# A change to a kernel

A Trainium2 kernel in Tile. Each change is traced through the code before it is run; then its result is given, and at the end why.

## The inputs

From the reference program:

~~~python
D_MODEL = 2048
BATCH = 1
SEQ = 256
DEPTH = 1
NSA_HEADS = 8
NSA_KV_HEADS = 2
NSA_GROUP = NSA_HEADS // NSA_KV_HEADS
HEAD_DIM = 128
NSA_DIM = NSA_HEADS * HEAD_DIM
NSA_KV_DIM = NSA_KV_HEADS * HEAD_DIM
CMP_BLOCK = 32
CMP_STRIDE = 16
SEL_BLOCK = 64
SEL_TOPK = 16
WINDOW = 512
WIN_Q_BLOCK = 128
SEL_Q_BLOCK = 64
ROPE_THETA = 10000.0
FORCE_SCORE = 1e9
DN_HEADS = 8
DN_HEAD_DIM = 128
DN_DIM = DN_HEADS * DN_HEAD_DIM
DN_CHUNK = 64
CONV_K = 4
D_FF = -(-(8 * D_MODEL) // (3 * 256)) * 256
NORM_EPS = 1e-6
NEG_INF = -1e30
IN_SPLITS = (NSA_DIM, 6 * NSA_KV_DIM, 3 * NSA_HEADS, 3 * DN_DIM, DN_DIM, DN_HEADS, DN_HEADS, 2 * D_MODEL)
N_IN = sum(IN_SPLITS)
kernel_name = 'hybrid_nsa_gdn_block'
_drawn_inputs = setup_inputs
def setup_inputs(seed: int = 0) -> dict:
    key = jax.random.key(seed)
    ks = jax.random.split(key, 24)
    def nrm(k, shape, fan_in):
        return jax.random.normal(k, shape, jnp.float32) * fan_in ** -0.5
    def gain(k, shape):
        return 1.0 + 0.02 * jax.random.normal(k, shape, jnp.float32)
    dt = jnp.exp(jax.random.uniform(ks[5], (DEPTH, DN_HEADS), jnp.float32, math.log(1e-3), math.log(1e-1)))
    return {
        'x': jax.random.normal(ks[0], (BATCH, SEQ, D_MODEL), jnp.float32),
        'norm1_w': gain(ks[1], (DEPTH, D_MODEL)),
        'w_in': nrm(ks[2], (DEPTH, D_MODEL, N_IN), D_MODEL),
        'conv_w': nrm(ks[3], (DEPTH, CONV_K, 1, 3 * DN_DIM), CONV_K),
        'a_log': jnp.log(jax.random.uniform(ks[4], (DEPTH, DN_HEADS), jnp.float32, 1.0, 16.0)),
        'dt_bias': dt + jnp.log(-jnp.expm1(-dt)),
        'dn_norm_w': gain(ks[6], (DEPTH, DN_HEAD_DIM)),
        'cmp_pe_k': 0.02 * jax.random.normal(ks[7], (DEPTH, CMP_BLOCK, HEAD_DIM), jnp.float32),
        'cmp_w1_k': nrm(ks[8], (DEPTH, CMP_BLOCK * HEAD_DIM, HEAD_DIM), CMP_BLOCK * HEAD_DIM),
        'cmp_w2_k': nrm(ks[9], (DEPTH, HEAD_DIM, HEAD_DIM), HEAD_DIM),
        'cmp_pe_v': 0.02 * jax.random.normal(ks[10], (DEPTH, CMP_BLOCK, HEAD_DIM), jnp.float32),
        'cmp_w1_v': nrm(ks[11], (DEPTH, CMP_BLOCK * HEAD_DIM, HEAD_DIM), CMP_BLOCK * HEAD_DIM),
        'cmp_w2_v': nrm(ks[12], (DEPTH, HEAD_DIM, HEAD_DIM), HEAD_DIM),
        'w_up_nsa': nrm(ks[13], (DEPTH, NSA_DIM, D_MODEL), NSA_DIM),
        'w_up_dn': nrm(ks[14], (DEPTH, DN_DIM, D_MODEL), DN_DIM),
        'w_o': nrm(ks[15], (DEPTH, D_MODEL, D_MODEL), D_MODEL),
        'norm2_w': gain(ks[16], (DEPTH, D_MODEL)),
        'w_ffn_gate': nrm(ks[17], (DEPTH, D_MODEL, D_FF), D_MODEL),
        'w_ffn_up': nrm(ks[18], (DEPTH, D_MODEL, D_FF), D_MODEL),
        'w_ffn_down': nrm(ks[19], (DEPTH, D_FF, D_MODEL), D_FF),
        'norm_f_w': gain(ks[20], (D_MODEL,)),
    }
def setup_inputs(seed=0):
    import zlib
    import numpy as np
    out = dict(_drawn_inputs(seed))
    spreads = {}
    factors = {'norm1_w': 4.38,
     'dn_norm_w': 8.0,
     'cmp_pe_k': 64.0,
     'cmp_pe_v': 64.0,
     'norm2_w': 13.811,
     'norm_f_w': 8.253}
    for name, (base, spread) in spreads.items():
        noise = np.random.default_rng([zlib.crc32(name.encode()), seed]).standard_normal(out[name].shape)
        drawn = base * np.exp(spread * noise) if base else spread * noise
        out[name] = __import__('jax').numpy.asarray(drawn.astype(out[name].dtype))
    for name, factor in factors.items():
        out[name] = (out[name] * factor).astype(out[name].dtype)
    return out
~~~

## The kernel

This version passes the check below. Parts that the changes do not touch are left out, as marked.

~~~python
import math
from contextlib import ExitStack
import concourse.bass as bass
import concourse.tile as tile
from concourse import mybir
F32 = mybir.dt.float32
F32R = mybir.dt.float32r
I32 = mybir.dt.int32
AF = mybir.ActivationFunctionType
OP = mybir.AluOpType
AX = mybir.AxisListType
P = 128
D = 2048
S = 256
# ... lines 15 to 20 stand in the diff
NEG = -1e30
SCALE = 128 ** -0.5
ZAB_W = [354, 354, 356]
CONSTS = [("ident", 128), ("utri", 128), ("offmask", 128), ("cm", 128), ("sel", 60), ("cmpm", 30),
          ("anyv", 2), ("rc", 256), ("rs", 256)]
SMALLS = [("cw", 96), ("n2", 16), ("pek", 32), ("pev", 32), ("w2k", 128), ("w2v", 128),
          ("dnw", 128), ("alog", 8), ("dtb", 8)]
def offsets(table):
    o, d = 0, {}
    for n, w in table:
        d[n] = (o, w)
        o += w
    return d, o
class Arena:
    def __init__(self):
        self.segs = {}
    def add(self, name, t, n):
        self.segs[name] = (t, [(0, n)])
    def idle(self, name, n):
        return self.segs[name][1] == [(0, n)]
    def drop(self, name, n):
        t, free = self.segs.pop(name)
        assert free == [(0, n)], (name, free)
    def alloc(self, shape, segs="m", p=P):
        n = math.prod(shape)
        n = (n + 7) // 8 * 8
        for s in segs:
            if s not in self.segs:
                continue
            t, free = self.segs[s]
            for i, (o, m) in enumerate(free):
                if m >= n:
                    free[i:i + 1] = [(o + n, m - n)] if m > n else []
                    return Buf(self, s, o, n, t[:p, o:o + math.prod(shape)], shape)
        raise MemoryError(f"arena: {shape} {n}: {[(k, v[1]) for k, v in self.segs.items()]}")
class Buf:
    def __init__(self, arena, seg, o, n, ap, shape):
        self.arena, self.seg, self.o, self.n = arena, seg, o, n
        if len(shape) == 2:
            ap = ap.rearrange("p (a b) -> p a b", b=shape[1])
        elif len(shape) == 3:
            ap = ap.rearrange("p (a b c) -> p a b c", b=shape[1], c=shape[2])
# ... lines 63 to 65 left out
    def free(self):
        f = self.arena.segs[self.seg][1]
        f.append((self.o, self.n))
# ... lines 69 to 75 left out
class Kern:
# ... lines 77 to 80 left out
    def nm(self, s):
        self.uid += 1
        return f"{s}{self.uid}"
    def add(self, gen, lane=0):
        self.lanes[lane].append(gen)
    def pump(self):
        for q in self.lanes:
            while q:
                try:
                    next(q[0])
                    break
                except StopIteration:
                    q.pop(0)
    def drain(self):
        while any(self.lanes):
            self.pump()
    def load(self, src, w, nk=4, parts=None):
        nc = self.nc
        raw = self.wp.tile([P, 2048], F32, tag="raw", bufs=3, name=self.nm("raw"))
        rv = raw[:, :nk * w].rearrange("p (k n) -> p k n", n=w)
        if parts:
            for i, (k0, k1) in enumerate(parts):
                self.on_load(k0, k1)
                (nc.scalar if i < 2 else nc.sync).dma_start(rv[:, k0:k1, :], src[:, k0:k1, :])
        else:
            nc.sync.dma_start(rv, src)
        return rv
    def split_one(self, rv, w, h, ahead):
        nc = self.nc
        hi = self.wp.tile([P, 1024], F32R, tag="hi", bufs=self.NH, name=self.nm("hi"))
        lo = self.wp.tile([P, 1088], F32R, tag="lo", bufs=self.NH, name=self.nm("lo"))
        hv = hi[:, :2 * w].rearrange("p (k n) -> p k n", n=w)
        lv = lo[:, :2 * w].rearrange("p (k n) -> p k n", n=w)
        with self.tc.high_priority(offset=self.HP):
            for k in range(2):
                self.pin(nc.scalar.activation(hv[:, k, :], rv[:, 2 * h + k, :], AF.Copy))
                ahead(2 * h + k)
                self.pin(nc.vector.tensor_tensor(lv[:, k, :], rv[:, 2 * h + k, :], hv[:, k, :].bitcast(F32), op=OP.subtract))
        return hv, lv
    def split(self, rv, w, h, o=0):
        nc = self.nc
        m = rv.shape[1] // 2
        hi = self.wp.tile([P, 1024], F32R, tag="hi", bufs=self.NH, name=self.nm("hi"))
        lo = self.wp.tile([P, 1088], F32R, tag="lo", bufs=self.NH, name=self.nm("lo"))
        hv = hi[:, :m * w].rearrange("p (k n) -> p k n", n=w)
        lv = lo[:, o:o + m * w].rearrange("p (k n) -> p k n", n=w)
        with self.tc.high_priority(offset=self.HP):
            nc.scalar.activation(hv, rv[:, m * h:m * h + m, :], AF.Copy)
            nc.vector.tensor_tensor(lv, rv[:, m * h:m * h + m, :], hv.bitcast(F32), op=OP.subtract)
        return hv, lv
    def group(self, srcs, acts, w=512, t_outer=False):
        if t_outer:
            ps = [self.aux("mm")[:], self.aux("mm")[:]]
        else:
            bank = self.pmain.tile([P, 2, 512], F32, tag="mm", name=self.nm("mm"))
            ps = [bank[:, t, :] for t in range(2)]
        n = len(srcs)
        tail = []
        for c, src in enumerate(srcs):
            rv = self.load(src, w)
            for h in range(2):
                hv, lv = self.split(rv, w, h)
                parts = []
                for k in range(2):
                    i = c * 4 + h * 2 + k
                    parts.append((w, acts(i), hv, lv, k, i == 0, i == 4 * n - 1))
                if t_outer and 2 * c + h >= 2 * n - 3:
                    tail += parts
                else:
                    for part in parts:
                        for t in range(2):
                            self.nat_mm(ps[t], t, *part)
                self.pump()
        for t in range(2):
            for part in tail:
                self.nat_mm(ps[t], t, *part)
        return ps
    def pair(self, srcs, acts, ws, first):
        bank = self.pmain.tile([P, 2, 512], F32, tag="mm", name=self.nm("mm"))
        ps = [[self.aux("mm")[:], self.aux("mm")[:]], [bank[:, t, :] for t in range(2)]]
        n = len(srcs[0])
        for c in range(n):
            for g in range(2):
                w, lead = ws[g], c == 0 and g == 0
                rv = self.load(srcs[g][c], w, parts=[(0, 1), (1, 2), (2, 4)] if lead else None)
                if g == (c == 0) and c + 1 < n:
                    first.load(c + 1)
                for h in range(2):
                    if lead:
                        hv, lv = self.split_one(rv, w, h, first.prep0)
                    else:
                        if g == 0:
                            first.prep(c, h)
                        hv, lv = self.split(rv, w, h)
                    for k in range(2):
                        i = c * 4 + h * 2 + k
                        for t in range(2):
                            self.nat_mm(ps[g][t], t, w, acts(i), hv, lv, k, i == 0, i == 4 * n - 1)
                    self.pump()
        return ps
    def group_t(self, srcs, acts, out=None):
        nc = self.nc
        ps = self.pmain.tile([P, 2, 512], F32, tag="mm", name=self.nm("mm"))[:, :, 0:256]
        n = len(srcs)
        for c, src in enumerate(srcs):
            rv = self.load(src, 256, nk=8)
            for h in range(2):
                hv, lv = self.split(rv, 256, h, 16 * self.nudge)
                self.nudge = False
                for p in range(3):
                    for k in range(4):
                        a = acts(c * 8 + h * 4 + k)
                        for f in range(2):
                            nc.tensor.matmul(ps[:, f], (hv, hv, lv)[p][:, k, f * P:f * P + P], a[:, p % 2, :],
                                             start=c + h + p + k == 0, stop=c == n - 1 and h + p + k == 6,
                                             skip_group_check=True)
                self.pump()
        if out is None:
            return ps
        nc.scalar.activation(out, ps, AF.Copy)
        return out
    def four(self, pool, tag, name, room, o):
        t = pool.tile([P, 4 * 2048 + room], F32R, tag=tag, name=name)
        return [t[:, o + 2048 * i:o + 2048 * (i + 1)].rearrange("p (l k n) -> p l k n", l=2, k=4) for i in range(4)]
    def hilo(self, out, v):
        self.hilo2(out[:, 0], out[:, 1], v)
    def hilo2(self, hi, lo, v):
        self.pin(self.nc.scalar.activation(hi, v, AF.Copy))
        self.nc.vector.tensor_tensor(lo, v, hi.bitcast(F32), op=OP.subtract)
    def nat_mm(self, ps, t, w, a, hv, lv, k, begin, last):
        nc = self.nc
        o = ps[:, :w]
        sl = slice(t * P, (t + 1) * P)
        nc.tensor.matmul(o, a[:, 0, sl], hv[:, k, :], start=begin, stop=False)
        nc.tensor.matmul(o, a[:, 0, sl], lv[:, k, :], start=False, stop=False)
        nc.tensor.matmul(o, a[:, 1, sl], hv[:, k, :], start=False, stop=last)
    def small(self, shape, name, dt=F32, bufs=None):
        kw = {} if bufs is None else dict(tag=name, bufs=bufs)
        tl = self.sp.tile([P] + list(shape), dt, name=self.nm(name), **kw)
        return tl
    def rsqrt(self, v, shape, tag):
        nc = self.nc
        y = self.small(shape, tag + "_y", bufs=2)
        u = self.small(shape, tag + "_u", bufs=2)
        nc.vector.tensor_scalar(y[:].bitcast(I32), v.bitcast(I32), -0.5, float(0x5F3759DF), op0=OP.mult, op1=OP.add)
        for _ in range(3):
# ... lines 227 to 230 left out
    def pin(self, ins):
        return self.tc.keep_in_program_order(ins)
    def aux(self, name="aux"):
        return self.paux.tile([P, 512], F32, tag="aux", bufs=3, name=self.nm(name))
    @staticmethod
    def v4(bank, b=128):
        return bank[:, :].rearrange("p (a b) -> p a b", b=b)
    def bc(self, col, n):
        a = col.shape[1]
        return col.unsqueeze(2).to_broadcast([P, a, n])
    def dn_small(self, ab):
        nc, V = self.nc, self.nc.vector
# ... lines 243 to 245 left out
        T = lambda n: self.small(sh, n)
        x, ax, e, den, s, z, q, r, g = [T("dn" + c) for c in "xaedszqrg"]
        eb = T("eb")
        nc.scalar.activation(eb[:], b, AF.Exp, scale=-1.0)
        V.tensor_scalar(eb[:], eb[:], 1.0, None, op0=OP.add)
        self.beta = T("beta")
        V.reciprocal(self.beta[:], eb[:])
        nega = self.small([8], "nega")
# ... lines 254 to 256 left out
        nc.scalar.activation(e[:], ax[:], AF.Exp, scale=-1.0)
        V.tensor_scalar(den[:], e[:], 2.0, None, op0=OP.add)
        V.reciprocal(den[:], den[:])
# ... lines 260 to 269 left out
        for _ in range(5):
            yield
        bank = self.aux("gcb")
        self.pin(nc.tensor.matmul(bank[:, :16], self.cs["utri"], g[:].rearrange("p a b -> p (a b)"), start=True, stop=True))
# ... lines 274 to 276 left out
        gbank = self.aux("gcT")
        nc.tensor.matmul(gbank[:16, :128], g[:].rearrange("p a b -> p (a b)"), self.cs["utri"], start=True, stop=True)
# ... lines 279 to 286 left out
        self.kd = self.small([8], "kd")
        self.brk = T("brk")
        yield
        for _ in range(3):
# ... lines 291 to 299 left out
        for _ in range(6):
            yield
        order = [(t, hg) for t in range(2) for hg in range(2)]
# ... lines 303 to 321 left out
        V = self.nc.vector
# ... lines 323 to 328 left out
        nc, V = self.nc, self.nc.vector
# ... lines 330 to 342 left out
        nc, V = self.nc, self.nc.vector
# ... lines 344 to 371 left out
        for _ in range(3):
# ... lines 373 to 385 left out
    def solve(self):
        nc, V = self.nc, self.nc.vector
# ... lines 388 to 391 left out
        bank = self.aux("bT")
# ... lines 393 to 396 left out
        for blk in range(4):
# ... lines 398 to 404 left out
        for b in range(4):
            sl = slice(32 * b, 32 * b + 32)
            nc.gpsimd.dma_start(scr[b].rearrange("h j i -> j h i"), self.MT[sl, :, sl])
        nc.gpsimd.dma_start(Lb[:64], scr[:].rearrange("b h j i -> (b h) j i"))
        self.D = ar.alloc([16, 128], "wm")
# ... lines 410 to 430 left out
        for b, sl in enumerate(diag):
            nc.gpsimd.dma_start(self.D[sl, :, sl], scrT[16 * b:16 * b + 16].rearrange("h i c -> i h c"))
        for _ in range(2):
# ... lines 434 to 436 left out
        for b, sl in enumerate(diag):
# ... lines 438 to 441 left out
        for _ in range(6):
            yield
    def prep_v(self, pre, cT, hg):
        nc, V = self.nc, self.nc.vector
        yield from self.conv_taps(pre, cT, 16 + hg * 4)
        for _ in range(2):
# ... lines 448 to 461 left out
        nc, V = self.nc, self.nc.vector
# ... lines 463 to 479 left out
        for _ in range(3):
# ... lines 481 to 490 left out
        for _ in range(2):
            yield
    def dn_main(self):
        nc, V = self.nc, self.nc.vector
# ... lines 495 to 537 left out
        def mm(lhs, rhs, name):
# ... lines 539 to 545 left out
        vn, St, o, tmp = {}, {}, {}, {}
# ... lines 547 to 610 left out
        nc, V = self.nc, self.nc.vector
# ... lines 612 to 626 left out
        nc, V = self.nc, self.nc.vector
        hs = slice(hg * 4, hg * 4 + 4)
        bank = self.aux("oT")
# ... lines 630 to 637 left out
        nc.scalar.activation(oh, bv, AF.Copy, scale=self.dnwc[:])
        V.scalar_tensor_tensor(ol, bv, self.dnwc[:], oh.bitcast(F32), op0=OP.mult, op1=OP.subtract)
        o.free()
    def rope(self, x):
        V = self.nc.vector
        t = self.ar.alloc([2, 256], "my")
        lo, hi = slice(0, 64), slice(64, 128)
        c, s = (self.cs[n].unsqueeze(1).to_broadcast([P, 2, 256]) for n in ("rc", "rs"))
        self.pin(V.tensor_tensor(t[lo], x[hi], s[hi], op=OP.mult))
        self.pin(V.tensor_tensor(t[hi], x[lo], s[lo], op=OP.mult))
        yield
        self.pin(V.tensor_tensor(x.ap, x.ap, c, op=OP.mult))
        self.pin(V.tensor_tensor(x.ap, x.ap, t.ap, op=OP.add))
        t.free()
        yield
    def nsa_kv(self):
        nc, V = self.nc, self.nc.vector
# ... lines 655 to 658 left out
        zt = self.xy.tile([P, ZW], F32R, tag="z", name="zkh")
# ... lines 660 to 685 left out
        for kind in range(2):
            bank = self.paux.tile([P, 512], F32, tag="acc", bufs=1, name=self.nm("hid"))
            for u in range(2):
                rv = self.load(self.t["w1"][kind * 2 + u], 512)
                for h in range(2):
                    hv, lv = self.split(rv, 512, h)
                    for k in range(2):
                        for q in range(2):
                            p = u * 8 + h * 4 + k * 2 + q
                            lhs = KH[:, kind, p:p + 67 * 16 + 1:16]
                            cs = slice(q * 256, q * 256 + 256)
# ... lines 697 to 719 left out
            if kind == 0:
                nc.tensor.matmul(bank[:, :30], self.sm["w2k"], y[:], start=True, stop=True)
                bv = bank[:, :30].rearrange("p (h c) -> p h c", h=2)
                hi, lo = zk[:, 0, :, 256:271], zk[:, 1, :, 256:271]
# ... lines 724 to 736 left out
    def nsa_q(self):
        nc, V = self.nc, self.nc.vector
# ... lines 739 to 792 left out
        def cmp_softmax(t, kvh):
            s = sc[t, kvh]
            sv = s[:, :, 0:15]
# ... lines 796 to 804 left out
            hi = pw[:, :, 0:64].rearrange("p j (a n) -> p j a n", a=2)[:, :, :, 0:15]
# ... lines 806 to 808 left out
        def cmp_transp(t, kvh):
            sc.pop((t, kvh))
            bank = self.aux("pct")
            for j in range(4):
                self.pin(nc.tensor.transpose(bank[:96, j * 128:j * 128 + 128], self.pw[kvh][:, j, :].bitcast(F32), self.cs["ident"]))
            V.tensor_copy(self.pT[kvh][:96], bank[:96, :])
        def transp(t, h, s):
            nb = t + 1
            bank = self.aux("pt")
            bv = self.v4(bank)
            for br in range(2):
                for kb in range(nb):
                    nc.tensor.transpose(bv[:, br * nb + kb, :], s[:, br, kb * P:(kb + 1) * P], self.cs["ident"])
            pt = ar.alloc([2 * nb, 128])
            nc.scalar.activation(pt.ap, bv[:, 0:2 * nb, :], AF.Copy)
            s.free()
            return pt
        def values(t, h, pt):
            kvh, nb, j = h // 4, t + 1, h % 4
            if j == 0:
                self.ob = self.paux.tile([P, 512], F32, tag="acc", bufs=1, name=self.nm("oacc"))
# ... lines 830 to 836 left out
        def cmp_values(t, kvh):
            ov = self.v4(self.ob)
            nc.tensor.matmul(self.ob[:], self.vcs[:96, kvh * 128:kvh * 128 + 128], self.pT[kvh][:96], start=False, stop=True, skip_group_check=True)
            if self.onsa is None:
                self.ar.drop("x", 4096)
                self.onsa = self.xy.tile([P, XW[0]], F32R, tag="x", name="onsa")[:, 48:].rearrange("p (l k n) -> p l k n", l=2, k=8)
            oh = self.onsa[:, 0, kvh * 4:kvh * 4 + 4, t * P:(t + 1) * P]
            ol = self.onsa[:, 1, kvh * 4:kvh * 4 + 4, t * P:(t + 1) * P]
            nc.scalar.activation(oh, ov, AF.Copy)
            V.tensor_tensor(ol, ov, oh.bitcast(F32), op=OP.subtract)
        heads = [(t, h) for t in range(2) for h in range(8)]
        ss, pts = {}, {}
        for i in range(len(heads) + 5):
# ... lines 850 to 868 left out
            for _ in range(2):
# ... lines 870 to 872 left out
    def build(self):
        ctx, tc, nc, t = self.ctx, self.tc, self.nc, self.t
        V = nc.vector
        self.NH = 3
        self.nudge = False
        self.HP = 600
        self.wp = ctx.enter_context(tc.tile_pool(name="wp", bufs=3))
        self.cp = ctx.enter_context(tc.tile_pool(name="cp", bufs=1))
        self.sp = ctx.enter_context(tc.tile_pool(name="sp", bufs=1))
        self.hp = ctx.enter_context(tc.tile_pool(name="hp", bufs=1))
        self.xy = ctx.enter_context(tc.tile_pool(name="xy", bufs=1))
        self.dram = ctx.enter_context(tc.tile_pool(name="dram", bufs=1, space=bass.MemoryType.DRAM))
        self.pmain = ctx.enter_context(tc.tile_pool(name="pmain", bufs=2, space=bass.MemoryType.PSUM))
        self.paux = ctx.enter_context(tc.tile_pool(name="paux", bufs=1, space=bass.MemoryType.PSUM))
# ... lines 887 to 890 left out
        self.cs = {n: ct[:, o:o + w] for n, (o, w) in co.items()}
# ... lines 892 to 895 left out
        nc.scalar.activation(warm[:], self.ones[:], AF.Copy)
        n1 = self.cp.tile([P, 16], F32, name="n1t")
        nc.sync.dma_start(n1[:], t["n1"])
        idle = self.aux("idle")
        for _ in range(9):
            self.pin(nc.tensor.matmul(idle[:, :128], self.ones[:, 0:1].to_broadcast([P, P]), self.ones[:, 1:2].to_broadcast([P, P]), start=True, stop=True))
        actx = ExitStack()
        MAIN = 12288
        ap_ = actx.enter_context(tc.tile_pool(name="arena", bufs=1))
        self.ar = Arena()
        main = ap_.tile([P, MAIN], F32, name="main")
        xs = self.xy.tile([P, XW[0]], F32, tag="x", name="xs")
        ys = self.xy.tile([P, XW[1]], F32, tag="y", name="ys")
        self.ar.add("m", main, MAIN)
        self.ar.add("x", xs, 4096)
        self.ar.add("y", ys, 4096)
        zs_ = self.xy.tile([P, ZW], F32, tag="z", name="zsg")
        ws_ = self.xy.tile([P, 4096], F32, tag="w", name="wsg")
        self.ar.add("z", zs_, ZW)
# ... lines 915 to 918 left out
        self.cq = self.small([2, 8], "cq")
# ... lines 920 to 922 left out
        hh = self.four(self.hp, "a", "hh", 16, 0)
        class First:
            def load(_, c):
                if c:
                    nc.sync.dma_start(xT[:, 4 * c:4 * c + 4, :], t["xT"][:, 4 * c:4 * c + 4, :])
            def part(_, k0, k1):
                nc.sync.dma_start(xT[:, k0:k1, :], t["xT"][:, k0:k1, :])
            def prep0(_, k):
                nw, hi, lo = n1[:, k:k + 1], hh[0][:, 0, k, :], hh[0][:, 1, k, :]
                self.pin(V.tensor_scalar(hi, xT[:, k, :], nw, None, op0=OP.mult))
                self.pin(V.scalar_tensor_tensor(lo, xT[:, k, :], nw, hi.bitcast(F32), op0=OP.mult, op1=OP.subtract))
            def prep(_, c, h):
                with tc.high_priority(offset=self.HP):
                    for k in (2 * h, 2 * h + 1):
                        kt = 4 * c + k
                        nw = n1[:, kt:kt + 1]
                        nc.scalar.activation(hh[c][:, 0, k, :], xT[:, kt, :], AF.Copy, scale=nw)
                        V.scalar_tensor_tensor(hh[c][:, 1, k, :], xT[:, kt, :], nw, hh[c][:, 0, k, :].bitcast(F32), op0=OP.mult, op1=OP.subtract)
        first = First()
        self.on_load = first.part
        hact = lambda k: hh[k // 4][:, :, k % 4, :]
        def norm_factor(ss, name):
            v = self.small([2], name + "v")
            V.tensor_scalar(v[:], ss, 1.0 / D, EPS, op0=OP.mult, op1=OP.add)
            r = self.rsqrt(v[:], [2], name)
            return r
        def row_bcast(r, name):
            bank = self.aux(name)
            for tt in range(2):
                self.pin(nc.tensor.matmul(bank[:, tt * P:(tt + 1) * P], r[:, tt:tt + 1].to_broadcast([P, P]), self.cs["ident"], start=True, stop=True))
# ... lines 953 to 956 left out
        ab = self.small([2, 16], "ab")
        self.gat = self.small([2, 24], "gat")
        rstd1 = self.small([2], "rstd1")
        def evac_zab(g, ps):
# ... lines 961 to 963 left out
            for tt in range(2):
                if g == 0:
                    V.tensor_scalar(ab[:, tt, :], ps[tt][:, 0:16], rstd1[:, tt:tt + 1], None, op0=OP.mult)
                    V.tensor_scalar(self.gat[:, tt, :], ps[tt][:, 16:40], rstd1[:, tt:tt + 1], None, op0=OP.mult)
                nc.scalar.activation(self.zs[:, tt, z0:z0 + w - o], ps[tt][:, o:w], AF.Silu, scale=rstd1[:, tt:tt + 1])
        def squares():
            for c in range(4):
                for _ in range(3):
                    yield
                if c == 2:
                    self.pin(nc.sync.dma_start(ct[:], t["consts"]))
                    self.pin(nc.sync.dma_start(st[:], t["smalls"]))
                self.pin(nc.scalar.activation(sq[:, c], xT[:, 4 * c:4 * c + 4, :], AF.Square))
                if c:
                    V.tensor_tensor(sq[:, 0], sq[:, 0], sq[:, c], op=OP.add)
        def rms1(ps):
            s1 = sq[:, 1, 0, :]
            V.tensor_reduce(s1, sq[:, 0].rearrange("p k n -> p n k"), axis=AX.X, op=OP.add)
            bank = self.aux("ssx")
            for tt in range(2):
                self.pin(nc.tensor.matmul(bank[:, tt:tt + 1], s1[:, tt * P:(tt + 1) * P], self.ones[:, 0:1], start=True, stop=True))
# ... lines 985 to 988 left out
            evac_zab(0, ps[0])
            yield
            evac_zab(1, ps[1])
# ... lines 992 to 996 left out
        ps = self.pair(zab[:2], hact, ZAB_W, first)
        self.add(rms1(ps))
        ps = self.group(zab[2], hact, ZAB_W[2])
        evac_zab(2, ps)
# ... lines 1001 to 1012 left out
        for n in ("rc", "rs"):
            V.tensor_tensor(self.cs[n], self.cs[n], self.R[:], op=OP.mult)
# ... lines 1015 to 1020 left out
        ps = self.group([t["nsav"][c] for c in range(4)], hact)
        self.vn = [self.ar.alloc([512]) for _ in range(2)]
        for tt in range(2):
            nc.scalar.activation(self.vn[tt].ap, ps[tt], AF.Copy, scale=rstd1[:, tt:tt + 1])
# ... lines 1025 to 1028 left out
        for g in range(16):
# ... lines 1030 to 1032 left out
            mg.append(m)
        self.drain()
        dact = lambda k: self.odn[:, :, k, :]
        nact = lambda k: self.onsa[:, :, k, :]
        for g in range(8):
            for m in (mg[g], mg[8 + g]):
                self.pin(nc.scalar.activation(m.ap, m.ap, AF.Sigmoid))
# ... lines 1040 to 1042 left out
        xa = self.four(self.hp, "a", "xa", 16, 16)
        xh = lambda g: xa[g // 2][:, :, g % 2 * 2:g % 2 * 2 + 2, :]
        for g in range(8):
# ... lines 1046 to 1049 left out
            if g:
                self.hilo(xh(g - 1), mg[7 + g].ap)
        self.hilo(xh(7), mg[15].ap)
        mact = lambda k: xa[k // 4][:, :, k % 4, :]
        actx.close()
        pb = ctx.enter_context(tc.tile_pool(name="pb", bufs=1, reuse_waits="tile"))
        x1 = []
        x1t = self.xy.tile([P, 2, D], F32, tag="w", name="x1t")
        for tt in range(2):
            xt = x1t[:, tt, :]
            nc.scalar.dma_start(xt, t["x"][:, tt, :])
            x1.append(xt)
        hh = self.four(pb, "h2", "h2", 48, 48)
        ss2 = self.small([2, 4], "ss2")
        for g in range(4):
            ps = self.group([t["wo"][g * 4 + c] for c in range(4)], mact)
            cs = slice(g * 512, g * 512 + 512)
            for tt in range(2):
                V.tensor_tensor(x1[tt][:, cs], ps[tt], x1[tt][:, cs], op=OP.add)
                junk = pb.tile([P, 512], F32, tag="tmp", bufs=4, name=self.nm("junk"))
                nc.scalar.activation(junk[:], x1[tt][:, cs], AF.Square, accum_out=ss2[:, tt, g:g + 1])
                bank = self.aux("x1T")
                bv = self.v4(bank)
                for j in range(4):
                    nc.tensor.transpose(bv[:, j, :], x1[tt][:, g * 512 + j * P:g * 512 + (j + 1) * P], self.cs["ident"])
                xw = pb.tile([P, 4, 128], F32, tag="tmp", bufs=4, name=self.nm("xw"))
                V.tensor_tensor(xw[:], bv, self.bc(self.sm["n2"][:, 4 * g:4 * g + 4], 128), op=OP.mult)
                self.hilo(hh[g][:, :, :, tt * P:(tt + 1) * P], xw[:])
        sst = self.small([2], "sst")
        V.tensor_reduce(sst[:], ss2[:], axis=AX.X, op=OP.add)
        r2 = norm_factor(sst[:], "r2")
        def bcast2():
            for _ in range(3):
                yield
            R2 = row_bcast(r2, "R2")
            self.nudge = True
# ... lines 1086 to 1164 stand in the diff
    ident = np.eye(P, dtype=f)
    utri = (i[:, None] <= i[None, :]).astype(f)
    offmask = (i[:, None] // 32 < i[None, :] // 32).astype(f)
    cm = np.where(i[None, :] <= i[:, None], 0.0, NEG).astype(f)
    sel = np.zeros((P, 2, 2, 15), f)
    for q in range(2):
        for h in range(2):
            for c in range(15):
                for l in range(2):
                    sel[l * 32 + h * 16 + c + q, q, h, c] = 1.0
                    sel[64 + l * 2 + q, q, h, c] = 1.0
    sel = sel.reshape(P, 60)
    tok = i[:, None, None] + P * np.arange(2)[None, :, None]
    end = np.arange(15)[None, None, :] * 16 + 31
    cmpm = np.where(end <= tok, 0.0, NEG).astype(f).reshape(P, 30)
    anyv = (tok[:, :, 0] >= 31).astype(f)
    inv = f(1.0) / (10000.0 ** (np.arange(0, P, 2) / P)).astype(f)
    ang = (np.arange(S, dtype=f)[:, None] * inv[None, :]).astype(f)
    cos, sin = np.cos(ang).astype(f), np.sin(ang).astype(f)
    rc = np.concatenate([cos, cos], axis=1).T
    rs = np.concatenate([sin, -sin], axis=1).T
    d = dict(ident=ident, utri=utri, offmask=offmask, cm=cm, sel=sel, cmpm=cmpm, anyv=anyv, rc=rc, rs=rs)
    return np.ascontiguousarray(np.concatenate([d[n] for n, _ in CONSTS], axis=1))
def pack(inp):
    import numpy as np
    C = np.ascontiguousarray
    def tiles(w, width):
        K, N = w.shape
# ... lines 1193 to 1200 left out
    out["x"] = C(x.reshape(2, P, D).transpose(1, 0, 2))
    zab = np.concatenate([w[:, 6680:6696], w[:, 2560:2584], w[:, 5656:6680]], axis=1)
    c0 = 0
    for i, n in enumerate(ZAB_W):
# ... lines 1205 to 1214 left out
    fg = tiles(g("w_ffn_gate"), 256).reshape(2 * NFG, 1, 2, P, 8, 256)
    fu = tiles(g("w_ffn_up"), 256).reshape(2 * NFG, 1, 2, P, 8, 256)
    out["wfg"] = np.concatenate([fg, fu], axis=1).reshape(NFG * 8, P, 8, 256)
    out["wd"] = tiles(g("w_ffn_down"), 512)
    w1 = [g("cmp_w1_k"), g("cmp_w1_v")]
    out["w1"] = C(np.stack([a.reshape(2, 2, 8, P, P).transpose(1, 3, 2, 0, 4) for a in w1]).reshape(4, P, 4, 512))
    rep = lambda v: np.broadcast_to(v[None, :], (P, v.shape[0]))
# ... lines 1222 to 1227 left out
    out["smalls"] = C(np.concatenate([d[n] for n, _ in SMALLS], axis=1))
    out["consts"] = host_consts(np)
    out["wf"] = C(rep(np.asarray(inp["norm_f_w"])))
    return out
def kernel(**inputs):
# ... lines 1233 to 1237 left out
    for name, a in pack(inputs).items():
        arrays[f"in_{name}"] = a
        aps[name] = nc.dram_tensor(f"in_{name}", a.shape, mybir.dt.from_np(a.dtype), kind="ExternalInput").ap()
    aps["out"] = nc.dram_tensor("out_y", (2, P, D), F32, kind="ExternalOutput").ap()
# ... lines 1242 to 1244 left out
    return r.results[0]["out_y"].reshape(1, S, D)
~~~

## The check

Each version is built for the chip and then run in the instruction-level simulator with its race detector on. The run must end, and the outputs must be finite and agree with the reference within bounds. A version can fail by a data race, a semaphore race, a deadlock, NaN or inf, wrong values, a read of memory that it has not written, or a refusal by the build. The simulator fills memory that was never written with NaN and refuses most reads of bytes that still belong to an earlier tile. Tile gives a tile its slot at its first write; tiles of one tag take their slots in the order in which the code first writes them, while other ready work may be reordered; a deadlock over slots is found when the kernel is built.

## Change 1, to the kernel above

~~~diff
--- before.py
+++ after.py
@@ -15,6 +15,7 @@
 NKT = D // P
 DFF = 5632
 NFG = DFF // 512
+SEVEN = (12, 13, 14, 15, 16, 17)
 EPS = 1e-6
 ZW = 4288
 XW = (4144, 4112, ZW)
@@ -1086,79 +1087,236 @@
             self.R2b = R2[:, None, :].to_broadcast([P, 2, 256])
         self.add(bcast2())
         h2 = lambda k: hh[k // 4][:, :, k % 4, :]
+        plain = [g for g in range(2 * NFG) if g not in SEVEN]
         fa = []
+        zt = None
         for g in range(2 * NFG):
-            i = g // 2
-            if g % 2 == 0:
-                if i < 4:
-                    if i == 0:
-                        fh = self.four(self.hp, "a", "fa", 16, 16)
-                    f = fh[i]
-                elif i < 10:
-                    if i % 2 == 0:
-                        j = i // 2 - 2
-                        xyt = self.xy.tile([P, XW[j]], F32R, tag="xyz"[j], name=f"fxy{i}")[:, 16 * (j == 1):][:, :4096].rearrange("p (a k n) -> p a k n", a=4, k=4)
-                    f = xyt[:, i % 2 * 2:i % 2 * 2 + 2]
-                else:
-                    f = pb.tile([P, 2064], F32R, name=f"fa{i}")[:, 16:].rearrange("p (l k n) -> p l k n", l=2, k=4)
-                fa.append(f)
             e = self.group_t([t["wfg"][g * 4 + c] for c in range(2)], h2)
             sgt = pb.tile([P, 2, 256], F32, tag="tmp", bufs=4, name=self.nm("sgt"))
             V.tensor_tensor(sgt[:], e, self.R2b, op=OP.mult)
             nc.scalar.activation(sgt[:], sgt[:], AF.Silu)
             nc.gpsimd.tensor_tensor(sgt[:], sgt[:], self.R2b, op=OP.mult)
             e = self.group_t([t["wfg"][g * 4 + 2 + c] for c in range(2)], h2)
+            if g in SEVEN:
+                if zt is None:
+                    zt = self.xy.tile([P, ZW], F32R, tag="z", name="pairs")
+                    fp = [zt[:, o:o + 512].bitcast(F32) for o in (0, 512, 1024, 1536, 3264, 3776)]
+                V.tensor_tensor(fp[SEVEN.index(g)].rearrange("p (k n) -> p k n", k=2), e, sgt[:], op=OP.mult)
+                continue
+            q = plain.index(g)
+            i = q // 2
+            if q % 2 == 0:
+                if i < 4:
+                    if i == 0:
+                        fh = self.four(self.hp, "a", "fa", 16, 16)
+                    f = fh[i]
+                else:
+                    j = i // 2 - 2
+                    if i % 2 == 0:
+                        xyt = self.xy.tile([P, XW[j]], F32R, tag="xyz"[j], name=f"fxy{i}")[:, 16 * (j == 1):][:, :4096].rearrange("p (a k n) -> p a k n", a=4, k=4)
+                    f = xyt[:, i % 2 * 2:i % 2 * 2 + 2]
+                fa.append(f)
             V.tensor_tensor(sgt[:], e, sgt[:], op=OP.mult)
-            self.hilo(fa[i][:, :, g % 2 * 2:g % 2 * 2 + 2, :], sgt[:])
-        fact = lambda k: fa[k // 4][:, :, k % 4, :]
-        w_ = pb.tile([P, 4 * 2048 + 48], F32, tag="h2", name="wf")[:, 0:D]
-        nc.scalar.dma_start(w_, t["wf"])
+            self.hilo(fa[i][:, :, q % 2 * 2:q % 2 * 2 + 2, :], sgt[:])
+        ct_ = pb.tile([P, 8240], F32R, tag="h2", name="comb")
+        v7 = lambda w: w.rearrange("p (m n) -> p m n", n=P)
+        left = []
+        for q in range(6):
+            if q < 4:
+                hi, lo = ct_[:, 1792 * q:1792 * q + 896], ct_[:, 1792 * q + 896:1792 * q + 1792]
+            elif q == 4:
+                hi, lo = zt[:, 0:896], zt[:, 896:1792]
+            else:
+                hi, lo = ct_[:, 7168:8064], zt[:, 1792:2688]
+            left.append((v7(hi), v7(lo)))
+        def sums(blk, lo):
+            a11, a21, a12, a22 = blk
+            V.tensor_tensor(lo(3), a21, a22, op=OP.add)
+            V.tensor_tensor(lo(5), a11, a21, op=OP.subtract)
+            V.tensor_tensor(lo(4), lo(3), a11, op=OP.subtract)
+            V.tensor_tensor(lo(6), a12, lo(4), op=OP.subtract)
+        def parts(hi, lo, v):
+            nc.scalar.activation(hi, v, AF.Copy)
+            V.tensor_tensor(lo, v, hi.bitcast(F32), op=OP.subtract)
+        def lefts():
+            z4 = zt[:, 0:2048].bitcast(F32).rearrange("p (q k t n) -> p q k t n", q=4, k=2, t=2)
+            c4 = ct_[:, 0:7168].rearrange("p (q l m n) -> p q l m n", q=4, l=2, m=7)
+            sums((z4[:, :, 0, 0], z4[:, :, 0, 1], z4[:, :, 1, 0], z4[:, :, 1, 1]), lambda m: c4[:, :, 1, m].bitcast(F32))
+            yield
+            parts(c4[:, :, 0, 0:2], c4[:, :, 1, 0:2], z4[:, :, :, 0])
+            parts(c4[:, :, 0, 2], c4[:, :, 1, 2], z4[:, :, 1, 1])
+            yield
+            for q in range(4):
+                hi, lo = left[q]
+                parts(hi[:, 3:7], lo[:, 3:7], lo[:, 3:7].bitcast(F32))
+                if q % 2:
+                    yield
+            for q in (4, 5):
+                hi, lo = left[q]
+                z1 = fp[q].rearrange("p (k t n) -> p k t n", k=2, t=2)
+                sums((z1[:, 0, 0], z1[:, 0, 1], z1[:, 1, 0], z1[:, 1, 1]), lambda m: lo[:, m].bitcast(F32))
+                yield
+                parts(hi[:, 0:2], lo[:, 0:2], z1[:, :, 0])
+                parts(hi[:, 2], lo[:, 2], z1[:, 1, 1])
+                parts(hi[:, 3:7], lo[:, 3:7], lo[:, 3:7].bitcast(F32))
+                yield
         ssf = self.small([2, 4], "ssf")
         sst = self.small([2], "sstf")
         rf = [None, None]
+        wf = [None] * 4
+        temp = lambda n: pb.tile([P, 512], F32, tag="tmp", bufs=4, name=self.nm(n))[:]
         def scaled(tt, q, eng):
             y = x1[tt][:, q * 512:q * 512 + 512]
             if q == 3:
-                self.pin(V.scalar_tensor_tensor(y, y, rf[tt][:], w_[:, 1536:2048], op0=OP.mult, op1=OP.mult))
+                self.pin(V.scalar_tensor_tensor(y, y, rf[tt][:], wf[3], op0=OP.mult, op1=OP.mult))
             elif eng is nc.scalar:
                 nc.scalar.activation(y, y, AF.Copy, scale=rf[tt][:])
             else:
                 eng.tensor_scalar(y, y, rf[tt][:], None, op0=OP.mult)
             (nc.scalar if eng is nc.scalar or q == 3 - tt else nc.sync).dma_start(t["out"][tt, :, q * 512:q * 512 + 512], y)
-        for g in range(4):
-            if g == 3:
+        b1 = self.pmain.tile([P, 2, 512], F32, tag="mm", name=self.nm("mm"))
+        one = [b1[:, 0, :], b1[:, 1, :], self.aux("mm")[:], self.aux("mm")[:]]
+        b2 = self.pmain.tile([P, 2, 512], F32, tag="mm", name=self.nm("mm"))
+        two = [b2[:, 0, :], b2[:, 1, :], self.aux("mm")[:], self.paux.tile([P, 512], F32, tag="acc", bufs=1, name="mmx")[:]]
+        self.add(lefts())
+        def halved(v):
+            m = v.shape[1]
+            hi = self.wp.tile([P, 1024], F32R, tag="hi", bufs=self.NH, name=self.nm("hi"))
+            lo = self.wp.tile([P, 1088], F32R, tag="lo", bufs=self.NH, name=self.nm("lo"))
+            hv = hi[:, :m * 512].rearrange("p (k n) -> p k n", n=512)
+            lv = lo[:, :m * 512].rearrange("p (k n) -> p k n", n=512)
+            with tc.high_priority(offset=self.HP):
+                nc.scalar.activation(hv, v, AF.Copy)
+                V.tensor_tensor(lv, v, hv.bitcast(F32), op=OP.subtract)
+            return hv, lv
+        for p in range(2):
+            acc, prod = (one, two) if p == 0 else (two, one)
+            begun = set()
+            def mm3(bank, ahi, alo, w, k, last=False):
+                begin = id(bank) not in begun
+                begun.add(id(bank))
+                hv, lv = w
+                nc.tensor.matmul(bank, ahi, hv[:, k, :], start=begin, stop=False)
+                nc.tensor.matmul(bank, ahi, lv[:, k, :], start=False, stop=False)
+                nc.tensor.matmul(bank, alo, hv[:, k, :], start=False, stop=last)
+            def weights(g):
+                raw = self.wp.tile([P, 2048], F32, tag="raw", name=self.nm("raw"))
+                rv = raw[:].rearrange("p (k n) -> p k n", n=512)
+                for c in range(2):
+                    nc.sync.dma_start(rv[:, 2 * c:2 * c + 2, :], t["wd"][(2 * p + c) * NFG + g // 2][:, g % 2 * 2:g % 2 * 2 + 2, :])
+                return rv
+            def four_of(q, c, w, ts=(0, 1), last=False):
+                a = fa[q // 2]
+                for k in range(2):
+                    for tt in ts:
+                        sl = slice(tt * P, tt * P + P)
+                        kk = q % 2 * 2 + k
+                        mm3(acc[2 * tt + c], a[:, 0, kk, sl], a[:, 1, kk, sl], w, k, last and k == 1)
+            def early():
+                p1, p5, p6, p7 = prod
+                ys = [x1[i // 2][:, 1024 * p + i % 2 * 512:][:, :512] for i in range(4)]
+                u, v, w = temp("u"), temp("v"), temp("w")
+                nc.scalar.activation(u, p1, AF.Copy)
+                V.tensor_tensor(ys[0], p1, ys[0], op=OP.add)
+                V.tensor_tensor(u, p6, u, op=OP.add)
+                yield
+                V.tensor_tensor(w, p5, u, op=OP.add)
+                V.tensor_tensor(v, p7, u, op=OP.add)
+                yield
+                V.tensor_tensor(ys[3], p5, ys[3], op=OP.add)
+                V.tensor_tensor(ys[1], w, ys[1], op=OP.add)
+                yield
+                V.tensor_tensor(ys[3], v, ys[3], op=OP.add)
+                V.tensor_tensor(ys[2], v, ys[2], op=OP.add)
+                yield
+            order = [(None, 0), (None, 1), (None, 2)]
+            for q in range(6):
+                order += [(q, 3 + 2 * q), (None, 4 + 2 * q)]
+            order += [(None, 15)]
+            tail = []
+            for n, (s7, q) in enumerate(order):
+                if s7 is not None:
+                    sv = weights(SEVEN[s7])
+                    hi, lo = left[s7]
+                    L = lambda bank, m, w, k, last=False: mm3(bank, hi[:, m, :], lo[:, m, :], w, k, last)
+                    end = s7 == 5
+                    p1, p5, p6, p7 = prod
+                rv = weights(plain[q])
+                if s7 is not None:
+                    w = halved(sv[:, 0:2, :])
+                    L(p1, 0, w, 0, end)
+                    L(acc[0], 1, w, 1)
+                    self.pump()
+                    w = halved(sv[:, 3:4, :])
+                    L(acc[1], 6, w, 0)
+                    d13 = pb.tile([P, 2, 512], F32, name="d13", tag="d13", bufs=1)
+                    d24 = pb.tile([P, 2, 512], F32, name="d24", tag="d24", bufs=1)
+                    if 1:
+                        V.tensor_tensor(d13[:], sv[:, 2:4, :], sv[:, 0:4:2, :], op=OP.subtract)
+                    self.pin(nc.gpsimd.tensor_tensor(d24[:, 0, :], sv[:, 3, :], d13[:, 0, :], op=OP.subtract))
+                    self.pin(nc.gpsimd.tensor_tensor(d24[:, 1, :], sv[:, 1, :], d24[:, 0, :], op=OP.subtract))
+                for c in range(2):
+                    w = halved(rv[:, 2 * c:2 * c + 2, :])
+                    if p == 1 and n > 12 and (n == 14 or c == 1):
+                        tail.append((q, c, w))
+                    else:
+                        four_of(q, c, w, last=n == len(order) - 1)
+                    if n or c:
+                        self.pump()
+                    if s7 is not None:
+                        w = halved((d13, d24)[c])
+                        if c == 0:
+                            L(p5, 3, w, 0, end)
+                            L(p7, 5, w, 1, end)
+                        else:
+                            L(p6, 4, w, 0, end)
+                            L(acc[2], 2, w, 1)
+                if s7 == 5:
+                    self.add(early())
+                if n == 13:
+                    wf[2 * p] = temp("wf")
+                    wf[2 * p + 1] = temp("wf")
+                    junk = temp("junk")
+                    for c in range(2):
+                        cs = slice(1024 * p + 512 * c, 1024 * p + 512 * c + 512)
+                        nc.scalar.dma_start(wf[2 * p + c], t["wf"][:, cs])
+            for tt in range(2):
+                for q, c, w in tail:
+                    four_of(q, c, w, (tt,), q == 15)
+            self.drain()
+            if p == 1:
                 self.pin(nc.scalar.activation(warm[:], self.ones[:], AF.Sqrt))
-            ps = self.group([t["wd"][g * NFG + c] for c in range(NFG)], fact, t_outer=g == 3)
-            cs = slice(g * 512, g * 512 + 512)
             for tt in range(2):
-                y = x1[tt][:, cs]
-                sv, part = sst[:, tt:tt + 1], ssf[:, tt, g:g + 1]
-                V.tensor_tensor(y, ps[tt], y, op=OP.add)
-                junk = pb.tile([P, 512], F32, tag="tmp", bufs=4, name=self.nm("junk"))
-                nc.scalar.activation(junk[:], y, AF.Square, scale=D ** -0.5, accum_out=part)
-                if g == 3 and tt == 1:
-                    scaled(0, 2, nc.scalar)
-                    scaled(0, 3, V)
-                if g == 3:
-                    root = self.small([1], f"root{tt}")
-                    nc.scalar.activation(root[:], part, AF.Sqrt, bias=sv)
-                V.tensor_scalar(sv, part, sv if g else EPS, None, op0=OP.add)
-                if g < 3:
-                    nc.gpsimd.tensor_tensor(y, y, w_[:, cs], op=OP.mult)
-                    continue
-                rf[tt] = r = self.small([1], f"rf{tt}")
-                V.reciprocal(r[:], root[:])
-                V.tensor_tensor(root[:], r[:], r[:], op=OP.mult)
-                V.scalar_tensor_tensor(root[:], root[:], -0.5, sv, op0=OP.mult, op1=OP.mult)
-                V.scalar_tensor_tensor(r[:], root[:], 1.5, r[:], op0=OP.add, op1=OP.mult)
-                if tt == 0:
-                    scaled(0, 0, nc.scalar)
-                    scaled(0, 1, nc.gpsimd)
-                else:
-                    scaled(1, 0, V)
-                    scaled(1, 1, nc.scalar)
-                    scaled(1, 2, V)
-                    scaled(1, 3, V)
+                for c in range(2):
+                    g = 2 * p + c
+                    cs = slice(g * 512, g * 512 + 512)
+                    y = x1[tt][:, cs]
+                    sv, part = sst[:, tt:tt + 1], ssf[:, tt, g:g + 1]
+                    V.tensor_tensor(y, acc[2 * tt + c], y, op=OP.add)
+                    nc.scalar.activation(junk, y, AF.Square, scale=D ** -0.5, accum_out=part)
+                    if g == 3 and tt == 1:
+                        scaled(0, 2, nc.scalar)
+                        scaled(0, 3, V)
+                    if g == 3:
+                        root = self.small([1], f"root{tt}")
+                        nc.scalar.activation(root[:], part, AF.Sqrt, bias=sv)
+                    V.tensor_scalar(sv, part, sv if g else EPS, None, op0=OP.add)
+                    if g < 3:
+                        nc.gpsimd.tensor_tensor(y, y, wf[g], op=OP.mult)
+                        continue
+                    rf[tt] = r = self.small([1], f"rf{tt}")
+                    V.reciprocal(r[:], root[:])
+                    V.tensor_tensor(root[:], r[:], r[:], op=OP.mult)
+                    V.scalar_tensor_tensor(root[:], root[:], -0.5, sv, op0=OP.mult, op1=OP.mult)
+                    V.scalar_tensor_tensor(r[:], root[:], 1.5, r[:], op0=OP.add, op1=OP.mult)
+                    if tt == 0:
+                        scaled(0, 0, nc.scalar)
+                        scaled(0, 1, nc.gpsimd)
+                    else:
+                        scaled(1, 0, V)
+                        scaled(1, 1, nc.scalar)
+                        scaled(1, 2, V)
+                        scaled(1, 3, V)
 def host_consts(np):
     f = np.float32
     i = np.arange(P)
~~~

### Trace

1. The diff, hunk by hunk.
 - `SEVEN` names six of the 22 FFN groups.
 - The gate/up loop keeps 16 `plain` groups in `fa` (tags a, x, y) and puts six raw f32 products in `zt` (tag z).
 - `comb` takes tag h2; `lefts` fills seven combinations per pair.
 - The down projection becomes two passes `p` over all eight PSUM banks, with `d13`/`d24` in `pb`, and `temp` tiles in tag tmp (4 slots).
 - `early` folds the product banks into `x1`. The norm tail runs token half outer, column block inner.

2. Algebra. `weights` gives rv rows 0..3 = b11, b21, b12, b22. `sums` gives m3 = a21+a22, m5 = a11-a21, m4 = m3-a11, m6 = a12-m4; `parts` gives m0, m1, m2 = a11, a12, a22. `d13` = (b12-b11, b22-b12); `d24[0]` = b22-d13[0]; `d24[1]` = b21-d24[0], the negated fourth Winograd factor. Products: p1 = a11·b11, acc[0] += a12·b21, acc[1] += m6·b22, p5 = m3·d13[0], p7 = m5·d13[1], p6 = m4·d24[0], acc[2] += a22·d24[1]. `early` adds p1 to block 0, p1+p6+p5 to block 1, p1+p6+p7 to block 2, and that plus p5 to block 3. This is Winograd's form with the right signs.

3. Indices. `plain` has 22-6 = 16 entries, so i is 0..7: 0..3 from `fh`, 4,5 from x, 6,7 from y. `order` has 3+12+1 = 16 entries and n equals q. `weights(plain[q])` uses `g // 2` and `g % 2 * 2` of the global group, matching 512-row chunks of `wd`.

4. Extents. `fp` offsets end at 3776+512 = 4288 = ZW. `ct_` uses up to 8064 of 8240. `left[4]` is zt 0..1792 and `left[5]`'s low half is 1792..2688; both overlap fp[0..3] but not fp[4], fp[5] at 3264 and up. Does `lefts` overwrite fp[0..3] too soon? Sums and parts for q 0..3 read z4 in the first two steps; the q=4 sums come in step five, and Tile orders the overlapping accesses of one tile.

5. Is `left[0]` written before n=3 uses it? Pumps before n=3 number 1 (n=0, c=1) plus 2 plus 2 = 5. Step three finishes pairs 0 and 1, step four pairs 2 and 3. Pair 5 finishes at step eight, and is used at n=13. No read precedes its write.

6. In-place `parts(hi[:, 3:7], lo[:, 3:7], lo...)` reads and writes the same elements with equal patterns, and `hi` is made before `lo` is replaced. The final writes that matmul consumes are F32R.

7. Space. `pb` loses `fa10`, 2064×4 = 8256 bytes, and gains two 4096-byte tiles, 8192. Tag h2 stays at 8240 columns.

8. PSUM. Two pmain tiles are four banks, aux three, acc one: eight. `one` and `two` split them 4/4 and live to the end; no later `aux` call is printed. `begun` uses ids of objects kept in these lists, so each bank gets exactly one `start` per pass. In pass 1 the old accumulators become products; their readers in the norm tail precede the new `start`, same tiles, so Tile orders them.

9. Legality. Each `early` instruction has at most one PSUM input (`u` is copied by ScalarE first), satisfying the Trainium skill's PSUM page, which says a second one reads as zeros. GpSimd gets `sv`, `d13`, `d24`, `y`, `wf` and `rf`, all SBUF. `halved((d13, d24)[c])` passes tiles without `[:]`; whether an instruction takes a bare tile is not settled by the printed lines.

10. Slots of tmp. First writes run wf0, wf1, u, w, v, junk over four slots. Does v hang? With wf0, wf1, u, w live, v's write must wait. The write to `ys[1]` that reads w stands after it in code but depends only on w and p5's earlier work, is unpinned, and may go ahead; it frees w's slot. `junk` comes after u, v and w. No cycle in dependencies.

11. Slots of hi/lo, NH = 3, in pass 1. The test `n > 12 and (n == 14 or c == 1)` defers (13,1), (14,0), (14,1), (15,1): four held sets, with (15,0) split between. Does (15,0) hang? It needs a slot held by (13,1). That set's readers in `tail` touch acc[1] and acc[3], whereas (15,0) writes acc[0] and acc[2]; banks differ, so they do not depend on (15,0). They are unpinned and ready, so they can run and release the slot. Then (15,1) takes the slot of (14,1), whose readers also touch only acc[1] and acc[3]. If matmuls were forced into code order this would be a deadlock; under the stated reordering no cycle exists.

12. Flags of that tail. (15,0) carries `last=True`, so acc[0] and acc[2] get `stop`, then tail (14,0) adds with `start=False` and never stops again. Is the sum lost? The Trainium skill's PSUM page says `last_mm` has no observable effect and the bits stay set, so the addition is kept; the read of acc[0] follows by tile dependency. Whether a group check objects to adding after a stop is not shown by any printed line. Product banks stop at s7=5 before `early` reads them.

13. Late binding. `early` reads `p`, `prod` and `L` reads `hi`, `lo` from the enclosing scope. `self.drain()` runs before `p` changes, and `L` is called in its own iteration. `early` finishes inside its pass.

14. Norm tail. For each tt, g runs 0,1 then 2,3; `sv` starts from EPS at g=0, accumulates, and at g=3 the root uses part plus sv. `scaled(0, 2)` comes after tt=0 has finished; `wf[3]` is loaded at n=13 of pass 1. Columns of pass 1 are untouched by pass 0's `wf` multiply.

15. Weighing. Nothing found fails with certainty. The riskiest access is the four deferred sets over three hi/lo slots, closed by the distinct banks in `acc[2 * tt + c]` and by unpinned matmuls; next is the add after `stop`. A pass is the forecast, with a slot deadlock the main alternative.

Verdict before the run: it passes the check (chance of passing: 62 in 100).

### Result

The version deadlocked.

~~~text
DeadlockException: Deadlock detected!
Tile hi1705_15155 (needed by I-15157, InstActivation from kernel.py::1189) is waiting for a slot of tag 'hi' of pool 'wp' (bufs=3); all of that tag's slots are held by hi1689_15114, hi1697_15136, hi1702_15146.
If the tiles on a line above must be live at the same time, raise bufs= for their tag or give some of them another tag.
  line 1400, in kernel: with tile.TileContext(nc) as tc, ExitStack() as ctx:
~~~

## Trying a fix

Step 11 counted the held sets but let the tail run ahead; the message refutes that. Counting `self.nm` calls back from hi1705, it is the hi tile of `halved` for (n, c) = (15, 0) in pass 1. The holders hi1689, hi1697 and hi1702 are (13, 1), (14, 0) and (14, 1), all put in `tail` by `n > 12 and (n == 14 or c == 1)`. Their matmuls stand in code after those of (15, 0), and acc[0] and acc[1] share the tile `b2`, so queue order likely holds them there. With NH = 3, the activation I-15157 has no slot. One repair is to defer at most three sets and claim no further hi or lo tile after them. Deferring only the last three halves does so, as `t_outer` does in `group`; raising NH would cost space.

~~~diff
--- before.py
+++ after.py
@@ -1258,5 +1258,5 @@
                 for c in range(2):
                     w = halved(rv[:, 2 * c:2 * c + 2, :])
-                    if p == 1 and n > 12 and (n == 14 or c == 1):
+                    if p == 1 and 2 * n + c >= 29:
                         tail.append((q, c, w))
                     else:
~~~

Only (14, 1), (15, 0) and (15, 1) are now deferred, exactly three sets over NH = 3, and no `halved` call follows them. The sets (13, 1) and (14, 0) are consumed at once, in code order. Each accumulator's `stop` now falls on its last matmul, since `q == 15` covers both columns in `tail`. Space is unchanged. The remaining risk is a fault the build had not reached: a race, or a bound on the values. The tmp slots raised no complaint in this message. Chance of passing: 85 in 100.

The patched version was refused by the build.

~~~text
DOES NOT COMPILE: [INTERNAL_ERROR] [NCC_INLA001] Unhandled exception with message: === BIR verification failed ===
Reason: Instruction output is consumed by FP32r matmult I-13616 but is not rounded to FP32r
Instruction: I-13516
Opcode: TensorTensor
Instruction Source: (TensorTensor: I-13516)Source Kernel "kernel:"File "kernel.py",line 1134
Output index: 0
Argument AP:
Access Pattern: [[8240,128],[1792,4],[1,128]]
Offset: 1280
Memory Location: {comb_13472}@SB<0,178304>(128x32960)#Internal DebugInfo: <comb_13472||[128, 8240]>
[cut]
~~~

### A second try, on top of the first

The slot fault is gone; the build now reaches a second fault that it hid. I-13516 is the first `tensor_tensor` of `sums`, for `lo(3)`: offset 1280 is 896 + 3·128 and step 1792 over four is `c4`. It writes f32 through `.bitcast(F32)` into `comb`, an F32R tile. Counted from it, I-13616 is the first matmul of `L(p1, 0, w, 0, end)`, which reads `comb` at offset 0. The bytes differ, so the rule likely goes by tile, and the later rounding in `parts` does not help. The same slip stands at `fp` in `zt` and at the sums of pairs 4 and 5. Rounding the sums themselves would lose their low halves, so a repair must keep f32 values in F32 tiles: `temp` for sums, an F32 `pairs`, and a second tile of tag z for halves.

~~~diff
--- before.py
+++ after.py
@@ -1100,6 +1100,6 @@
             if g in SEVEN:
                 if zt is None:
-                    zt = self.xy.tile([P, ZW], F32R, tag="z", name="pairs")
-                    fp = [zt[:, o:o + 512].bitcast(F32) for o in (0, 512, 1024, 1536, 3264, 3776)]
+                    zt = self.xy.tile([P, ZW], F32, tag="z", name="pairs")
+                    fp = [zt[:, o:o + 512] for o in (0, 512, 1024, 1536, 3264, 3776)]
                 V.tensor_tensor(fp[SEVEN.index(g)].rearrange("p (k n) -> p k n", k=2), e, sgt[:], op=OP.mult)
                 continue
@@ -1120,4 +1120,5 @@
             self.hilo(fa[i][:, :, q % 2 * 2:q % 2 * 2 + 2, :], sgt[:])
         ct_ = pb.tile([P, 8240], F32R, tag="h2", name="comb")
+        zl = self.xy.tile([P, ZW], F32R, tag="z", name="combz")
         v7 = lambda w: w.rearrange("p (m n) -> p m n", n=P)
         left = []
@@ -1126,7 +1127,7 @@
                 hi, lo = ct_[:, 1792 * q:1792 * q + 896], ct_[:, 1792 * q + 896:1792 * q + 1792]
             elif q == 4:
-                hi, lo = zt[:, 0:896], zt[:, 896:1792]
+                hi, lo = zl[:, 0:896], zl[:, 896:1792]
             else:
-                hi, lo = ct_[:, 7168:8064], zt[:, 1792:2688]
+                hi, lo = ct_[:, 7168:8064], zl[:, 1792:2688]
             left.append((v7(hi), v7(lo)))
         def sums(blk, lo):
@@ -1140,24 +1141,17 @@
             V.tensor_tensor(lo, v, hi.bitcast(F32), op=OP.subtract)
         def lefts():
-            z4 = zt[:, 0:2048].bitcast(F32).rearrange("p (q k t n) -> p q k t n", q=4, k=2, t=2)
-            c4 = ct_[:, 0:7168].rearrange("p (q l m n) -> p q l m n", q=4, l=2, m=7)
-            sums((z4[:, :, 0, 0], z4[:, :, 0, 1], z4[:, :, 1, 0], z4[:, :, 1, 1]), lambda m: c4[:, :, 1, m].bitcast(F32))
-            yield
-            parts(c4[:, :, 0, 0:2], c4[:, :, 1, 0:2], z4[:, :, :, 0])
-            parts(c4[:, :, 0, 2], c4[:, :, 1, 2], z4[:, :, 1, 1])
-            yield
-            for q in range(4):
+            src = list(fp)
+            for q in range(6):
+                if q == 4:
+                    for r in (4, 5):
+                        src[r] = temp("pair")
+                        V.tensor_copy(src[r], fp[r])
                 hi, lo = left[q]
-                parts(hi[:, 3:7], lo[:, 3:7], lo[:, 3:7].bitcast(F32))
-                if q % 2:
-                    yield
-            for q in (4, 5):
-                hi, lo = left[q]
-                z1 = fp[q].rearrange("p (k t n) -> p k t n", k=2, t=2)
-                sums((z1[:, 0, 0], z1[:, 0, 1], z1[:, 1, 0], z1[:, 1, 1]), lambda m: lo[:, m].bitcast(F32))
-                yield
+                z1 = src[q].rearrange("p (k t n) -> p k t n", k=2, t=2)
+                s = v7(temp("sums"))
+                sums((z1[:, 0, 0], z1[:, 0, 1], z1[:, 1, 0], z1[:, 1, 1]), lambda m: s[:, m - 3])
                 parts(hi[:, 0:2], lo[:, 0:2], z1[:, :, 0])
                 parts(hi[:, 2], lo[:, 2], z1[:, 1, 1])
-                parts(hi[:, 3:7], lo[:, 3:7], lo[:, 3:7].bitcast(F32))
+                parts(hi[:, 3:7], lo[:, 3:7], s)
                 yield
         ssf = self.small([2, 4], "ssf")
~~~

Every write into `comb` and `combz` now rounds to F32R, and every f32 value lies in an F32 tile. The copies of pairs 4 and 5 let `pairs` end before `combz` is first written, so tag z needs no second slot. At most four tmp tiles are live, before `early` takes its own. Pair q is written at pump q + 1, and five pumps precede n = 3. Remaining risks are another unrounded producer behind the cut message, a hidden race, or the value bounds. Chance of passing: 77 in 100.

The patched version passed the check.

The run confirms both repairs together: the slots of `hi` suffice and the build accepts the tiles that matmuls read; it was not run on a chip. The patch cures both faults. It gives up one deferred set and the wide instructions over four pairs, and adds two copies. The F32 `pairs` tile was not tested apart from the rest. `early` still leans on reordering: wf, wf, u, w and v share four tmp slots.

## Why change 1 failed

At each first write of a tag, the sets already held for a later loop plus the one being written must fit in `bufs`, unless a held set can be released first. Here (13, 1), (14, 0) and (14, 1) held all three slots when (15, 0) was to be written; code and message give this. Before the change, `2 * c + h >= 2 * n - 3` deferred only the last three halves.

The refusal gives the second rule: a `tensor_tensor` or `activation` write into a tile that an FP32r matmul reads must be rounded, even one over which a rounded write follows. Before, `hilo` wrote the F32R tiles of `fa` only with rounded outputs.

On a chip. The build stops while the instructions are being ordered, so no program exists and nothing reaches a chip.

The trace in hindsight. Step 11 went wrong. It counted four held sets, saw (15,0) "split between", then closed with "They are unpinned and ready, so they can run and release the slot." Distinct banks were taken as proof that the later matmuls would overtake, without asking whether anything orders them; `acc[0]` and `acc[1]` are `b2[:, 0, :]` and `b2[:, 1, :]` of one tile. The message shows that the deferred matmuls did not release a slot, but not what held them. Step 11 itself named the deadlock if order were forced; the forecast should have followed that. Step 15 repeats the false closing when it calls the risk "closed by the distinct banks".

Step 6 missed the second fault. It noted that "The final writes that matmul consumes are F32R" and stopped there, but the unrounded writes before them, through `.bitcast(F32)` into `comb`, were enough for the build to refuse. A later rounded write over the same bytes was no excuse.

Step 10 makes a like supposition about VectorE work, and there it held: with `wf` written at `n == 13`, v needs a fifth tmp slot in code order while wf, wf, u and w are live. The patched version keeps those five tiles over four slots and passed, so w's reader did run ahead of v's first write.

To carry over. When a change defers the readers of pooled tiles to a later loop, go through the first writes of the tag in code order, and at each count the sets deferred so far plus the one being written, against `bufs`. A set whose readers all stand before that write does not count. Do not close an excess from distinct banks alone; it holds only if the readers of a held set do run before that write. Keep unrounded f32 values out of F32R tiles that matmuls read, even where a rounded write follows.
